# A change to a kernel

A Trainium2 kernel in Tile. Each change is traced through the code before it is run; then its result is given, and at the end why.

## The inputs

From the reference program:

~~~python
D_MODEL = 1024
BATCH = 1
SEQ = 512
DEPTH = 1
HEAD_DIM = 64
FOX_HEADS = 8
MOBA_HEADS = 8
FOX_WIDTH = FOX_HEADS * HEAD_DIM
MOBA_WIDTH = MOBA_HEADS * HEAD_DIM
ROPE_DIM = HEAD_DIM // 4
ROPE_THETA = 500000.0
FOX_Q_BLOCK = 128
FOX_FORGET_BIAS = 2.0
MOBA_BLOCK = 256
MOBA_TOPK = 3
MOBA_Q_CHUNK = 32
RMS_EPS = 1e-6
IN_SPLITS = (FOX_WIDTH, FOX_WIDTH, FOX_WIDTH, FOX_WIDTH,
             MOBA_WIDTH, MOBA_WIDTH, MOBA_WIDTH, MOBA_WIDTH,
             D_MODEL, D_MODEL, FOX_HEADS)
IN_WIDTH = 4 * FOX_WIDTH + 4 * MOBA_WIDTH + 2 * D_MODEL + FOX_HEADS
kernel_name = "fox_moba_gated_hybrid"
_drawn_inputs = setup_inputs
def setup_inputs(seed: int = 0) -> dict:
    key = jax.random.key(seed)
    ks = jax.random.split(key, 12)
    f32 = jnp.float32
    x = jax.random.normal(ks[0], (BATCH, SEQ, D_MODEL), f32)
    norm_g = 1.0 + 0.02 * jax.random.normal(ks[1], (DEPTH, D_MODEL), f32)
    w_in = jax.random.normal(ks[2], (DEPTH, D_MODEL, IN_WIDTH), f32) * D_MODEL ** -0.5
    b_f = FOX_FORGET_BIAS + 0.1 * jax.random.normal(ks[3], (DEPTH, FOX_HEADS), f32)
    b_gate = 0.02 * jax.random.normal(ks[4], (DEPTH, 2, D_MODEL), f32)
    fox_q_g = 1.0 + 0.02 * jax.random.normal(ks[5], (DEPTH, HEAD_DIM), f32)
    fox_k_g = 1.0 + 0.02 * jax.random.normal(ks[6], (DEPTH, HEAD_DIM), f32)
    moba_q_g = 1.0 + 0.02 * jax.random.normal(ks[7], (DEPTH, HEAD_DIM), f32)
    moba_k_g = 1.0 + 0.02 * jax.random.normal(ks[8], (DEPTH, HEAD_DIM), f32)
    w_fox = jax.random.normal(ks[9], (DEPTH, FOX_WIDTH, D_MODEL), f32) * FOX_WIDTH ** -0.5
    w_moba = jax.random.normal(ks[10], (DEPTH, MOBA_WIDTH, D_MODEL), f32) * MOBA_WIDTH ** -0.5
    w_out = jax.random.normal(ks[11], (DEPTH, D_MODEL, D_MODEL), f32) * D_MODEL ** -0.5
    return {"x": x, "norm_g": norm_g, "w_in": w_in, "b_f": b_f, "b_gate": b_gate,
            "fox_q_g": fox_q_g, "fox_k_g": fox_k_g, "moba_q_g": moba_q_g,
            "moba_k_g": moba_k_g, "w_fox": w_fox, "w_moba": w_moba, "w_out": w_out}
def setup_inputs(seed=0):
    import zlib
    import numpy as np
    out = dict(_drawn_inputs(seed))
    spreads = {}
    factors = {'norm_g': 8.0,
     'b_f': 6.431,
     'b_gate': 8.0,
     'fox_q_g': 8.0,
     'fox_k_g': 8.0,
     'moba_q_g': 8.0,
     'moba_k_g': 8.0}
    for name, (base, spread) in spreads.items():
        noise = np.random.default_rng([zlib.crc32(name.encode()), seed]).standard_normal(out[name].shape)
        drawn = base * np.exp(spread * noise) if base else spread * noise
        out[name] = __import__('jax').numpy.asarray(drawn.astype(out[name].dtype))
    for name, factor in factors.items():
        out[name] = (out[name] * factor).astype(out[name].dtype)
    return out
~~~

## The kernel

This version passes the check below. Parts that the changes do not touch are left out, as marked.

~~~python
from contextlib import ExitStack
import concourse.bass as bass
import concourse.tile as tile
from concourse import mybir
from concourse._compat import with_exitstack
F32 = mybir.dt.float32
F32R = mybir.dt.float32r
AF = mybir.ActivationFunctionType
OP = mybir.AluOpType
AX = mybir.AxisListType
P = 128
S = 512
D = 1024
NT = S // P
KT = D // P
HD = 64
CW = 256
EPS = 1e-6
NEG = -3.0e38
WARM = 9
WR = 4
C_NG, C_BG, C_FQ, C_FK, C_MQ, C_MK, C_BF, C_GQ, C_GK, C_END = 0, 8, 24, 25, 26, 27, 28, 36, 52, 68
@with_exitstack
def fox_moba_kernel(ctx: ExitStack, tc, xT, x, w_in, w_fl, w_fox, w_moba, w_out, cst, rope, out):
    nc = tc.nc
    V, A, G, T = nc.vector, nc.scalar, nc.gpsimd, nc.tensor
    con = ctx.enter_context(tc.tile_pool(name="con", bufs=1))
    sb = ctx.enter_context(tc.tile_pool(name="sb", bufs=1))
    dr = ctx.enter_context(tc.tile_pool(name="dr", bufs=1, space=bass.MemoryType.DRAM))
    ps = ctx.enter_context(tc.tile_pool(name="ps", bufs=1, space=bass.MemoryType.PSUM))
    stage = {}
    def enter(name):
        if stage:
            stage.pop("guard").__exit__(None, None, None)
        stage["guard"] = tc.tile_pool(name=name, bufs=1, reuse_waits="tile")
        stage["pool"] = stage["guard"].__enter__()
    def t2(tag, bufs, name, shape=(P, 512), dt=F32):
        pool = stage["pool"] if tag in ("qs", "pt", "pc", "ys") else sb
        return pool.tile(list(shape), dt, name=name, tag=tag, bufs=bufs)
    def pst(tag, bufs, name):
        return ps.tile([P, 512], F32, name=name, tag=tag, bufs=bufs)
# ... lines 42 to 45 left out
    XT, RAW = {}, {}
    def first_loads():
        def xt(eng, k):
            XT[k] = t2("y", 15, f"xt{k}")
            eng.dma_start(out=XT[k], in_=xT[:, k, :])
        def w(k0, k1):
            hf = k0 // 4
            if hf not in RAW:
                RAW[hf] = sb.tile([P, 4, CW], F32, name=f"wr_fqa{hf}", tag="wr", bufs=WR)
            nc.sync.dma_start(out=RAW[hf][:, k0 - 4 * hf:k1 - 4 * hf], in_=w_in[0, :, k0:k1, :])
# ... lines 56 to 73 left out
    warm = t2("u", 4, "warm", (P, P), dt=F32R)
    V.memset(warm.bitcast(F32), 0.0)
    wsc = t2("u", 4, "wsc", (P, 2))
# ... lines 77 to 81 left out
    G.memset(ones, 1.0)
    G.affine_select(ident, ones, pattern=[[1, P]], compare_op=OP.is_equal, fill=0.0,
                    base=0, channel_multiplier=-1)
    G.affine_select(triU, ones, pattern=[[1, P]], compare_op=OP.is_ge, fill=0.0,
                    base=0, channel_multiplier=-1)
    G.memset(mask, 0.0)
    G.affine_select(mask[:, 384:512], mask[:, 384:512], pattern=[[-1, P]], compare_op=OP.is_ge,
                    fill=NEG, base=0, channel_multiplier=1)
    def last_on(engine):
        return next(i for i in reversed(nc.cur_bb.bb.instructions) if i.engine == engine)
    def behind(engine=mybir.EngineType.DVE):
        return tc.issue_after(last_on(engine))
    Gh = con.tile([P, KT, S], F32R, name="Gh")
    Gl = con.tile([P, KT, S], F32R, name="Gl")
    Z = {}
    def split_x(*ks):
        for k in ks:
            Z[k] = [stage["pool"].tile([P, S], F32R, name=f"Z{hl}{k}") for hl in "hl"]
            for c in (slice(0, 256), slice(256, S)) if k == 0 else (slice(0, S),):
                xt = XT[k][:, c]
                zh, zl = (z[:, c] for z in Z[k])
                A.activation(zh, xt, AF.Copy, scale=col(C_NG + k))
# ... lines 104 to 115 stand in the diff
        nc.sync.dma_start(out=raw, in_=w_in[c0 // CW, :, 4 * hf:4 * hf + 4, :])
        hi, lo = split(raw, CW, f"{name}{hf}")
        f = wfl[:, 4 * hf:4 * hf + 4, :]
        A.activation(hi[:, :, CW:264], f, AF.Copy)
        V.tensor_tensor(out=lo[:, :, CW:264], in0=f, in1=hi[:, :, CW:264].bitcast(F32), op=OP.subtract)
        chunks.setdefault(name, []).append((hi, lo))
    def first_split(hf, between):
        raw = RAW[hf]
        hi = sb.tile([P, 4, 264], F32R, name=f"wh_fqa{hf}", tag="wh", bufs=4)
        lo = sb.tile([P, 4, 264], F32R, name=f"wl_fqa{hf}", tag="wl", bufs=4)
        for q, xs in enumerate(between):
            k = slice(2 * q, 2 * q + 2) if hf else slice(max(q, 2 * q - 2), max(q + 1, 2 * q))
            if hf == 0 and q < 2:
                with behind():
                    V.tensor_copy(hi[:, k, :CW], raw[:, k])
            else:
                A.activation(hi[:, k, :CW], raw[:, k], AF.Copy)
            with behind():
                V.tensor_tensor(out=lo[:, k, :CW], in0=raw[:, k], in1=hi[:, k, :CW].bitcast(F32), op=OP.subtract)
            split_x(*xs)
        chunks.setdefault("fqa", []).append((hi, lo))
    COLS = {}
    off = 0
    for nm in ("fq", "fk", "fv", "fz", "mq", "mk", "mv", "mz"):
        for hfn in ("a", "b"):
            COLS[nm + hfn] = off
            off += CW
    for nm in ("ga", "gb"):
# ... lines 144 to 156 stand in the diff
                preps[done["preps"]]()
# ... lines 158 to 163 stand in the diff
            group(name)
            return
        if name == "WO":
            group_o()
            return
        w, n, cnt = ((w_fox, int(name[2]), 1) if name[:2] == "wf" else (w_moba, int(name[2]), 1) if name[:2] == "wm"
# ... lines 170 to 180 stand in the diff
    mm = con.tile([P, NT], F32, name="mm")
    r = con.tile([P, NT], F32, name="r")
    e2 = con.tile([P, NT], F32, name="e2")
    mh = con.tile([P, 8], F32, name="mh")
    def x_stats():
        G.memset(mh, -0.5)
        for t in range(NT):
            for hf in range(2):
                xt = t2("u", 4, f"x{t}{hf}") if t == NT - 1 else t2("y", 15, f"x{t}{hf}")
                nc.sync.dma_start(out=xt, in_=x[t * P:(t + 1) * P, hf * 512:(hf + 1) * 512])
                A.activation(xt, xt, AF.Square, accum_out=ms2[:, t, hf:hf + 1])
        V.tensor_add(mm, ms2[:, :, 0], ms2[:, :, 1])
        V.tensor_scalar(mm, mm, 1.0 / D, EPS, op0=OP.mult, op1=OP.add)
        V.tensor_scalar(e2, mm, EPS, None, op0=OP.mult)
        G.tensor_tensor(out=r, in0=mm, in1=mh[:, :NT], op=OP.pow)
    rbc = con.tile([P, S], F32, name="rbc")
    def norm_row():
# ... lines 198 to 200 left out
        A.activation(rbc, p, AF.Copy)
    def normalise(*ks):
        for k in ks:
            V.scalar_tensor_tensor(XT[k], XT[k], col(C_NG + k), rbc, op0=OP.mult, op1=OP.mult)
            A.activation(Gh[:, k, :], XT[k], AF.Copy)
            V.tensor_tensor(out=Gl[:, k, :], in0=XT[k], in1=Gh[:, k, :].bitcast(F32), op=OP.subtract)
    HT = S // 2
    S_dram = [dr.tile([4, P, 4, HT], F32, name=f"s_dram{hl}") for hl in "hl"]
    S_AT = {"S3": 0, "S2": 1, "S1": 2, "S4": 3}
    SB = []
    def make_sums(k):
        def tl(tag, dt=F32):
            return t2("y", 15, f"sum_{tag}", dt=dt)
# ... lines 214 to 216 left out
        s3, s2, s1, s4 = f0[:, 0:HT], f0[:, HT:S], f1[:, 0:HT], f1[:, HT:S]
        for o, x, y, op in ((s3, a[:, 0:HT], a[:, HT:S], OP.subtract), (s1, a[:, HT:S], b[:, HT:S], OP.add),
                            (s2, s1, a[:, 0:HT], OP.subtract), (s4, b[:, 0:HT], s2, OP.subtract)):
            V.tensor_tensor(out=o, in0=x, in1=y, op=op)
        for i, f in enumerate((f0, f1)):
            hl = [tl("sh", F32R), tl("sl", F32R)]
            A.activation(hl[0], f, AF.Copy)
            V.tensor_tensor(out=hl[1], in0=f, in1=hl[0].bitcast(F32), op=OP.subtract)
            out.extend((d[2 * i:2 * i + 2, :, k, :].rearrange("s p t -> p s t"),
                        t.bitcast(F32).rearrange("p (s t) -> p s t", t=HT)) for d, t in zip(S_dram, hl))
# ... lines 227 to 230 left out
    def load_sums():
        for i in range(4):
            SB.append([stage["pool"].tile([P, 4, HT], F32R, name=f"S{i}{hl}") for hl in "hl"])
            for d, t in zip(S_dram, SB[i]):
                nc.gpsimd.dma_start(out=t.bitcast(F32), in_=d[i])
    def left(what, k):
        if what[0] == "S":
            return [x[:, k] for x in SB[S_AT[what]]]
        t, kk = int(what[1]) - 1, 4 * (int(what[2]) - 1) + k
        return [x[:, kk, t * HT:(t + 1) * HT] for x in (Gh, Gl)]
# ... lines 241 to 246 left out
    def unit_mm(p, name, t, hfs=(0, 1), first=True, last=True):
        n = 264 if name == "fka" else CW
        for hf in hfs:
            hi, lo = chunks[name][hf]
            for k in range(4):
                kk = 4 * hf + k
                st = slice(t * P, (t + 1) * P)
                T.matmul(p[:, :n], Gh[:, kk, st], hi[:, k, :n], start=(kk == 0), stop=False)
                T.matmul(p[:, :n], Gh[:, kk, st], lo[:, k, :n], start=False, stop=False)
                T.matmul(p[:, :n], Gl[:, kk, st], hi[:, k, :n], start=False, stop=(kk == KT - 1))
    def evac_qk(p, name, t):
        if name not in QN:
            QN[name] = sb.tile([P, NT, CW], F32, name=f"qn_{name}", tag="qk", bufs=4)
        A.activation(QN[name][:, t, :], p[:, :CW], AF.Copy)
        if name == "fka":
            V.scalar_tensor_tensor(xf[:, t, :], p[:, CW:264], r[:, t:t + 1], col(C_BF, 8),
                                   op0=OP.mult, op1=OP.add)
        if t % 2:
            norm_qk(name, slice(t - 1, t + 1))
            if name[0] == "m":
                do_rope(name, slice(t - 1, t + 1))
    def norm_qk(name, ts):
        qn = QN[name][:, ts, :]
        sq = t2("u", 4, "sq", (P, 2, CW))
        ss = sb.tile([P, 2, 4], F32, name="ss", tag="ss", bufs=4)
        ff = sb.tile([P, 2, 4], F32, name="ff", tag="ff", bufs=4)
        A.activation(sq, qn, AF.Square)
        V.tensor_reduce(out=ss, in_=sq.rearrange("p t (h d) -> p t h d", d=HD), axis=AX.X, op=OP.add)
        if name in ("fqa", "fka"):
            V.scalar_tensor_tensor(ss, ss, 1.0 / HD, e2[:, ts, None].to_broadcast([P, 2, 4]), op0=OP.mult, op1=OP.add)
        else:
            V.tensor_scalar(ss, ss, 1.0 / HD, EPS, op0=OP.mult, op1=OP.add)
        f2 = ff.rearrange("p t h -> p (t h)")
        G.tensor_tensor(out=f2, in0=ss.rearrange("p t h -> p (t h)"), in1=mh, op=OP.pow)
        q3 = qn.rearrange("p t (h d) -> p (t h) d", d=HD)
        G.tensor_tensor(out=q3, in0=q3, in1=f2[:, :, None].to_broadcast([P, 8, HD]), op=OP.mult)
    def evac_v(p, name, t):
        if name not in VT:
            VT[name] = sb.tile([P, NT, 4, P], F32R, name=f"v_{name}", tag="v", bufs=2)
        v = VT[name]
        pv = p[:, :CW].rearrange("p (h d) -> p h d", d=HD)
        A.activation(v[:, t, :, 0:HD], pv, AF.Copy)
        V.tensor_tensor(out=v[:, t, :, HD:P], in0=pv, in1=v[:, t, :, 0:HD].bitcast(F32), op=OP.subtract)
# ... lines 290 to 302 left out
    def do_rope(name, ts):
# ... lines 304 to 307 left out
        G.tensor_tensor(out=ra, in0=qn[:, :, :, 0:16],
                        in1=tab[:, ts, None, 0:16].to_broadcast([P, 2, 4, 16]), op=OP.mult)
        G.tensor_tensor(out=rb[:, :, :, 0:8], in0=qn[:, :, :, 8:16],
                        in1=tab[:, ts, None, 16:24].to_broadcast([P, 2, 4, 8]), op=OP.mult)
        G.tensor_tensor(out=rb[:, :, :, 8:16], in0=qn[:, :, :, 0:8],
                        in1=tab[:, ts, None, 24:32].to_broadcast([P, 2, 4, 8]), op=OP.mult)
        G.tensor_tensor(out=qn[:, :, :, 0:16], in0=ra, in1=rb, op=OP.add)
    def first_qk(name, tags):
        banks = [pst(tg, n, f"{name}_{i}") for i, (tg, n) in enumerate(tags)]
        n = 264 if name == "fka" else CW
        for kk in range(KT):
            hi, lo = chunks[name][kk // 4]
            k = kk % 4
            for t in range(NT):
                st = slice(t * P, (t + 1) * P)
                T.matmul(banks[t][:, :n], Z[kk][0][:, st], hi[:, k, :n], start=(kk == 0), stop=False)
                T.matmul(banks[t][:, :n], Z[kk][0][:, st], lo[:, k, :n], start=False, stop=False)
                T.matmul(banks[t][:, :n], Z[kk][1][:, st], hi[:, k, :n], start=False, stop=(kk == KT - 1))
# ... lines 326 to 335 left out
    def tr_mm(p, name, c):
        cc = slice(c * P, (c + 1) * P)
        for hf in range(2):
            hi, lo = chunks[name][hf]
            for k in range(4):
                kk = 4 * hf + k
                gh, gl = Z[kk] if name[0] == "f" else (Gh[:, kk, :], Gl[:, kk, :])
                T.matmul(p, hi[:, k, cc], gh, start=(kk == 0), stop=False)
                T.matmul(p, hi[:, k, cc], gl, start=False, stop=False)
                T.matmul(p, lo[:, k, cc], gh, start=False, stop=(kk == KT - 1))
    ZS = {}
    def unit_z(name, c):
        def go():
            p = (tp if name == "fzb" else pj)(f"pz_{name}{c}")
            tr_mm(p, name, c)
            z = t2("y", 15, f"zs_{name}{c}")
            s = t2("y", 15, "sg") if name == "mzb" else t2("u", 4, "sg")
            if name[0] == "f":
                V.tensor_tensor(out=z, in0=p, in1=rbc, op=OP.mult)
                A.activation(s, z, AF.Tanh, scale=0.5)
                V.scalar_tensor_tensor(z, s, 1.0, z, op0=OP.add, op1=OP.mult)
            else:
                A.activation(s, p, AF.Tanh, scale=0.5)
                V.scalar_tensor_tensor(z, s, 1.0, p, op0=OP.add, op1=OP.mult)
            ZS[name[0], 2 * (name[2] == "b") + c] = z
        return go
    LR = con.tile([64, S], F32R, name="LR")
    KLt, Q2t = {}, {}
    def zero_kl():
        for o in range(2):
            Q2t[o] = stage["pool"].tile([P, S], F32R, name=f"Q2{o}")
        for b in range(2):
            for o in range(2):
                KLt.setdefault(o, []).append(stage["pool"].tile([P, S], F32R, name=f"KL{o}{b}"))
        for o in range(2):
            rows = slice(HD, P) if o == 0 else slice(0, HD)
            for tl in KLt[o] + [Q2t[o]]:
                G.memset(tl[rows, :].bitcast(F32), 0.0)
    FG = []
    def forget_exp():
# ... lines 376 to 378 left out
        V.tensor_scalar(na, f2, -1.0, None, op0=OP.mult)
        V.tensor_tensor(out=na, in0=na, in1=f2, op=OP.min)
        A.activation(e, na, AF.Exp)
    def forget():
# ... lines 383 to 386 left out
        V.tensor_scalar(d, e, 2.0, None, op0=OP.add)
        V.reciprocal(d, d)
        V.tensor_tensor(out=s, in0=e, in1=d, op=OP.mult)
        V.tensor_tensor(out=s2, in0=s, in1=s, op=OP.mult)
        V.tensor_scalar(acc, s2, 1.0 / 17, None, op0=OP.mult)
        for k in (15, 13, 11, 9, 7, 5, 3):
            V.scalar_tensor_tensor(acc, acc, 1.0 / k, s2, op0=OP.add, op1=OP.mult)
        V.scalar_tensor_tensor(acc, acc, 1.0, s, op0=OP.add, op1=OP.mult)
        V.tensor_scalar(lf, f2, 0.0, None, op0=OP.min)
        V.scalar_tensor_tensor(lf, acc, -2.0, lf, op0=OP.mult, op1=OP.add)
        l3 = lf.rearrange("p (t h) -> p t h", h=8)
        V.memset(pre[:, 0, :], 0.0)
        for t in range(1, NT):
            V.tensor_tensor(out=pre[:, t, :], in0=pre[:, t - 1, :], in1=l3[:, t - 1, :], op=OP.add)
# ... lines 401 to 406 left out
        V.tensor_scalar(c8, pc[:, :n].rearrange("p (t h) -> p t h", h=8), 8.0, None, op0=OP.mult)
        V.tensor_copy(ch, c8)
        V.tensor_tensor(out=cl, in0=c8, in1=ch.bitcast(F32), op=OP.subtract)
        c4 = t2("u", 4, "c4", (P, NT, 64))
        V.memset(c4[:, :, 0:16], 1.0)
        V.memset(c4[:, :, 48:64], 1.0)
        V.tensor_copy(c4[:, :, 16:24], ch.bitcast(F32))
        V.tensor_copy(c4[:, :, 24:32], cl.bitcast(F32))
        V.tensor_scalar(c4[:, :, 32:40], ch.bitcast(F32), -1.0, None, op0=OP.mult)
        V.tensor_scalar(c4[:, :, 40:48], cl.bitcast(F32), -1.0, None, op0=OP.mult)
        pl = tp("p_LR")
        for t in range(NT):
            T.transpose(pl[:64, t * P:(t + 1) * P], c4[:, t, :], ident)
        A.activation(LR, pl[:64, :], AF.Copy)
    def moba_begin():
        for o in range(2):
# ... lines 423 to 435 stand in the diff
    R_dram = dr.tile([16, NT, P], F32, name="r_dram")
    def attn_group(br, half, gq, gk):
        fox = br == "f"
        qn, kn = QN[f"{br}q{half}"], QN[f"{br}k{half}"]
        hb = 4 * (half == "b") + (0 if fox else 8)
        last = br + half == "mb"
        direct = br + half != "fa"
        st = {}
        def Tr(pr):
            def go():
                pq, pk = tp("p_qT"), tp("p_kT")
                for t in range(NT):
                    T.transpose(pq[:, t * P:(t + 1) * P], qn[:, t, pr * P:(pr + 1) * P], ident)
                for t in range(NT):
                    T.transpose(pk[:, t * P:(t + 1) * P], kn[:, t, pr * P:(pr + 1) * P], ident)
                for o in range(2):
                    h = 2 * pr + o
                    me, ot = (slice(0, HD), slice(HD, P)) if o == 0 else (slice(HD, P), slice(0, HD))
                    qs = t2("qs", 4, "QS", dt=F32R)
                    kh = t2("qs", 4, "KH", dt=F32R)
                    kl = KLt[o][pr]
                    A.activation(qs[me, :], pq[me, :], AF.Copy, scale=gq[me, :])
                    V.scalar_tensor_tensor(qs[ot, :], pq[me, :], gq[me, :], qs[me, :].bitcast(F32),
                                           op0=OP.mult, op1=OP.subtract)
                    A.activation(kh[me, :], pk[me, :], AF.Copy, scale=gk[me, :])
                    if direct:
                        A.activation(kh[ot, :], pk[me, :], AF.Copy, scale=gk[me, :])
                    else:
                        nc.scalar.dma_start(out=kh[ot, :].bitcast(F32), in_=kh[me, :].bitcast(F32))
                    V.scalar_tensor_tensor(kl[me, :], pk[me, :], gk[me, :], kh[me, :].bitcast(F32),
                                           op0=OP.mult, op1=OP.subtract)
                    q2 = qs
                    if fox:
                        q2 = Q2t[o]
                        lr = slice(HD, HD + 4) if o == 0 else slice(0, 4)
# ... lines 471 to 473 left out
                        if direct:
# ... lines 475 to 477 left out
                    st[h] = (qs, kh, kl, q2)
            return go
        def Aa(h):
            def go():
                qs, kh, kl, q2 = st[h]
                hh = hb + h
                pts = []
                for i in range(NT):
                    n = P * (i + 1)
                    lg = pst("lg", 2, "lg")
                    qt = slice(i * P, (i + 1) * P)
                    T.matmul(lg[:, :n], qs[:, qt], kh[:, :n], start=True, stop=False)
                    T.matmul(lg[:, :n], q2[:, qt], kl[:, :n], start=False, stop=True)
                    pt = stage["pool"].tile([P, n], F32, name=f"p{i}", tag=f"p{i}", bufs=2)
                    V.tensor_tensor_reduce(pt, lg[:, :n], mask[:, 512 - n:512], -0.125, 3.0e38,
                                           op0=OP.add, op1=OP.min, accum_out=mkn[:, hh, i:i + 1])
                    A.activation(pt, pt, AF.Exp, bias=mkn[:, hh, i:i + 1], scale=-1.0,
                                 accum_out=rs[:, hh, i:i + 1])
                    pts.append(pt)
                st[h] = pts
# ... lines 498 to 505 left out
        def sums_out(pr):
# ... lines 507 to 509 left out
            rt = sb.tile([8, P], F32, name="rinv_t", tag="rinv_t", bufs=1)
            A.activation(rt, p[:8, :P], AF.Copy, scale=0.5)
            A.dma_start(out=R_dram[h0:h0 + 2].rearrange("h t p -> (h t) p"), in_=rt)
        def sums_in(pr):
            rb = st["r", pr] = (t2("u", 4, "rinv_bc") if last and pr else
                                stage["pool"].tile([P, S], F32, name="rinv_bc", tag="rinv_bc", bufs=1))
# ... lines 516 to 518 left out
        def Bb(h):
            def go():
                pts, vt = st[h], VT[f"{br}v{half}"]
# ... lines 522 to 525 left out
                def spl(p, n):
                    tag, w, bufs = ("pt", 512, 4) if n == 512 else ("pc", 256, 2)
                    hi = t2(tag, bufs, "pth", (P, w), F32R)
                    lo = t2(tag, bufs, "ptl", (P, w), F32R)
                    A.activation(hi[:, :n], p[:, :n], AF.Copy)
                    V.tensor_tensor(out=lo[:, :n], in0=p[:, :n], in1=hi[:, :n].bitcast(F32), op=OP.subtract)
                    return hi, lo
                def pvm(j, hl, c0, n, start, stop):
                    T.matmul(pv[:, P * j:P * j + n], vt[:, j, h, :], hl[0][:, c0:c0 + n], start=start, stop=False)
                    T.matmul(pv[:, P * j:P * j + n], vt[:, j, h, :], hl[1][:, c0:c0 + n], start=False, stop=stop)
# ... lines 536 to 553 left out
                if o == 0:
                    st["y", pr] = t2("u", 4, "ypair") if last and pr else t2("ys", 1, "ypair")
                y = st["y", pr]
                me, ot = (slice(0, HD), slice(HD, P)) if o == 0 else (slice(HD, P), slice(0, HD))
                sh = t2("u", 4, "ysh")
                A.activation(sh[me, :], pv[ot, :], AF.Copy)
                V.tensor_tensor(out=y[me, :], in0=pv[me, :], in1=sh[me, :], op=OP.add)
                if o == 0:
                    sums_out(pr)
                elif pr:
                    sums_in(1)
            return go
        def Yp(pr):
# ... lines 567 to 580 stand in the diff
    def br_mm(p, name, br, c):
        hi, lo = chunks[name][0]
        cc = slice(c * P, (c + 1) * P)
        for k in range(4):
            yh, yl = Y[br, k]
            T.matmul(p, hi[:, k, cc], yh, start=(k == 0), stop=False)
            T.matmul(p, hi[:, k, cc], yl, start=False, stop=False)
            T.matmul(p, lo[:, k, cc], yh, start=False, stop=(k == 3))
    def unit_f(i, c):
        def go():
            j = 2 * i + c
            p = pj(f"pf{j}")
            br_mm(p, f"wf{i}", "f", c)
            if j == 0:
                f = sb.tile([P, 4, S], F32, name="f03", tag="v", bufs=2)
                FS[0], FS[1] = f[:, 0:2, :], f[:, 2:4, :]
            elif j in (4, 6):
                FS[j // 2] = sb.tile([P, 2, S], F32, name=f"f{j}", tag="qk", bufs=4)
            A.activation(FS[i][:, c, :], p, AF.Copy)
        return go
    SG = {}
# ... lines 602 to 609 stand in the diff
        def sub(o, a, b):
            V.tensor_tensor(out=o, in0=a, in1=b, op=OP.subtract)
        def load(key, nm, hf):
            def go():
                R[key] = sb.tile([P, 4, CW], F32, name=f"wr_{nm}{hf}", tag="wr", bufs=WR)
                nc.sync.dma_start(out=R[key], in_=w_in[COLS[nm] // CW, :, 4 * hf:4 * hf + 4, :])
            return go
        def prep(n):
            def go():
                if n == 1:
                    sub(R["11"], R["12"], R["11"])
                    sub(R["12"], R["22"], R["12"])
                elif n == 3:
                    sub(R["12"], R["22"], R["11"])
                elif n == 5:
                    sub(R["21"], R["21"], R["12"])
                key = ("11", "12", "21", "12", "11", "21", "22")[n]
                B[n] = split(R[key], CW, f"{name}{n}")
            return go
        for key, nm, hf, last in (("11", wa, 0, 4), ("12", wb, 0, 5), ("22", wb, 1, 6), ("21", wa, 1, 5)):
            loads.append((load(key, nm, hf), base + last))
        preps.extend(prep(n) for n in range(7))
        def product(n):
            what, b = PRODUCTS[n]
            if n < 3:
                st[b] = pst(("pj", "tp", "tp")[b - 1], (2, 3, 3)[b - 1], f"pb{b}_{name}")
            p = st[b]
            hi, lo = B[n]
            for c in range(2):
                o = p[:, c * HT:(c + 1) * HT]
                cc = slice(c * P, (c + 1) * P)
                for k in range(4):
# ... lines 642 to 645 left out
                    T.matmul(o, lo[:, k, cc], lh, start=False, stop=(k == 3), skip_group_check=True)
        def two(a):
            return a.rearrange("p (c t) -> p c t", t=HT)
        def keep(n, b):
            st["e", n] = stage["pool"].tile([P, S], F32, name=f"e{n}_{name}", tag="e", bufs=3)
            A.activation(st["e", n], st[b], AF.Copy)
        def add(u, half, n, b):
            V.tensor_tensor(out=u[:, :, half * HT:(half + 1) * HT], in0=two(st[b]), in1=two(st["e", n]), op=OP.add)
        def evac(n):
            if n == 0:
                if ga or i == 0:
                    u = [sb.tile([P, 2, S], F32, name=f"u{name}{q}", tag="qk", bufs=4) for q in range(2)]
                else:
                    v4 = sb.tile([P, 4, S], F32, name=f"u{name}", tag="v", bufs=2)
                    u = [v4[:, 0:2, :], v4[:, 2:4, :]]
                st["u"] = u
                keep(1, 1)
            elif n == 1:
                keep(3, 3)
            elif n == 2:
                add(st["u"][0], 0, 1, 2)
            elif n == 3:
                keep(2, 1)
            elif n == 4:
                add(st["u"][1], 1, 3, 1)
            elif n == 5:
                add(st["u"][0], 1, 2, 3)
# ... lines 673 to 692 stand in the diff
                if q == 0:
                    A.activation(u[:, c, :], u[:, c, :], AF.Sigmoid, bias=col(bg + j0 + c))
                else:
                    A.activation(u[:, c, 0:HT], two(st[1])[:, c, :], AF.Sigmoid, bias=col(bg + j0 + c))
                    A.activation(u[:, c, HT:S], u[:, c, HT:S], AF.Sigmoid, bias=col(bg + j0 + c))
            if ga:
                f = FS[j0 // 2]
                V.tensor_tensor(out=f, in0=u, in1=f, op=OP.mult)
            else:
                SG[j0 // 2] = u
        def unit(n):
            def go():
# ... lines 705 to 713 left out
    def merge_a(i, c):
        if True:
# ... lines 716 to 719 left out
            V.tensor_tensor(out=u, in0=p, in1=u, op=OP.mult)
            V.tensor_tensor(out=u, in0=u, in1=FS[i][:, c, :], op=OP.add)
    def merge_b(i, c):
        if True:
            j = 2 * i + c
            u = SG[i][:, c, :]
            n = HT if j < 4 else S
            tiles = [stage["pool"].tile([P, S], F32R, name=f"mg{j}{q}", tag="mg", bufs=6) if i % 2
                     else t2("y", 15, f"mg{j}{q}", dt=F32R) for q in range(n // HT)]
            mh_, ml_ = (tiles[0][:, 0:HT], tiles[0][:, HT:S]) if j < 4 else tiles
            A.activation(mh_, u[:, 0:n], AF.Copy)
            V.tensor_tensor(out=ml_, in0=u[:, 0:n], in1=mh_.bitcast(F32), op=OP.subtract)
            MG[j] = (mh_, ml_)
    O_AT = {"S3": (0, HT), "S1": (0, 0), "S2": (4, 0), "S4": (4, HT)}
    def so(what, hl):
        k, c = O_AT[what]
        return (Gh, Gl)[hl][:, k:k + 4, c:c + HT]
    SF = {}
    def sum_o(m, what):
        a, b = SG[m], SG[m + 2]
        x, y, op = {"S1": (a[:, :, HT:S], b[:, :, HT:S], OP.add), "S2": (SF.get((m, "S1")), a[:, :, 0:HT], OP.subtract),
                    "S4": (b[:, :, 0:HT], SF.get((m, "S2")), OP.subtract),
                    "S3": (a[:, :, 0:HT], a[:, :, HT:S], OP.subtract)}[what]
        f = SF[m, what] = stage["pool"].tile([P, S], F32, name=f"so_{what}{m}", tag="sf", bufs=4).rearrange("p (k t) -> p k t", t=HT)
        V.tensor_tensor(out=f, in0=x, in1=y, op=op)
    def parts_o(m, what):
        f = SF[m, what]
        hi, lo = (so(what, q)[:, 2 * m:2 * m + 2, :] for q in range(2))
        A.activation(hi, f, AF.Copy)
        V.tensor_tensor(out=lo, in0=f, in1=hi.bitcast(F32), op=OP.subtract)
    O_PRODUCTS = (("A11", "11", 1), ("A12", "21", 2), ("S4", "22", 4), ("S3", "T3", 3), ("S2", "T2", 1),
                  ("S1", "T1", 1), ("A22", "T4", 3))
    def group_o():
        R, B, b, e = {}, {}, {}, {}
        base = len(preps)
        def src(key, c):
# ... lines 756 to 761 left out
        def load(key, c, pool=sb):
            tag, bufs = ("wr", WR) if pool is sb else ("wx", 4)
            R[key, c] = pool.tile([P, 4, CW], F32, name=f"wr_o{key}{c}", tag=tag, bufs=bufs)
            nc.sync.dma_start(out=dst(key, c), in_=src(key, c))
        def minus(key, c, plus):
            A.activation(R[key, c], R[key, c], AF.Copy, scale=-1.0)
            G.dma_start(out=dst(key, c), in_=src(plus, c), accum_op=OP.add)
        def sub(key, c, x, y):
            V.tensor_tensor(out=wide(R[key, c]), in0=wide(R[x, c]), in1=wide(R[y, c]), op=OP.subtract)
        def prep(n, c):
            def go():
                key = ("11", "21", "22", "12", "22", "11", "21")[n]
                if (n, c) == (2, 0):
                    hi, lo = (stage["pool"].tile([P, 4, CW], F32R, name=f"w{q}_o{n}{c}") for q in "hl")
                else:
                    hi, lo = (sb.tile([P, 4, 264], F32R, name=f"w{q}_o{n}{c}", tag=f"w{q}", bufs=4) for q in "hl")
                A.activation(wide(hi), wide(R[key, c]), AF.Copy)
                V.tensor_tensor(out=wide(lo), in0=wide(R[key, c]), in1=wide(hi).bitcast(F32), op=OP.subtract)
                B[n, c] = [wide(t).rearrange("p (n k c) -> p n k c", n=2, c=CW) for t in (hi, lo)]
                if n == 0:
                    minus("11", c, "12")
            return go
        for key in ("11", "21"):
            for c in range(2):
                loads.append((lambda key=key, c=c: load(key, c), base + 13))
        groups["prep"] = lambda n, cs=(0, 1): [prep(n, c)() for c in cs]
        def late_loads():
            for key in ("22", "12"):
                for c in range(2):
                    load(key, c, stage["pool"])
            for c in range(2):
                minus("12", c, "22")
        def left_o(what, k, t):
            if what[0] == "S":
                return [so(what, q)[:, k, t * P:(t + 1) * P] for q in range(2)]
            t0 = HT * (int(what[1]) - 1) + t * P
            return [z[:, t0:t0 + P] for z in MG[4 * (int(what[2]) - 1) + k]]
        def product(n):
            what, _, at = O_PRODUCTS[n]
# ... lines 801 to 805 left out
            for t, c in ((0, slice(0, 2)),) + (((1, slice(0, 1)), (1, slice(1, 2))) if at == 3 else ((1, slice(0, 2)),)):
                o = b[at][t + c.start].rearrange("p (n c) -> p n c", n=2)[:, 0:c.stop - c.start, :]
                for k in range(4):
                    hi, lo = B[n, k // 2]
# ... lines 810 to 812 left out
                    T.matmul(o, gh, lo[:, c, r, :], start=False, stop=False, skip_group_check=True)
                    T.matmul(o, gl, hi[:, c, r, :], start=False, stop=(k == 3), skip_group_check=True)
        def keep(at, tq, cq):
            e[at] = sb.tile([P, 2, S], F32, name=f"eo{at}", tag="qk", bufs=4)
            for t in range(2):
                if at == 3 and t:
                    for c in range(2):
                        A.activation(e[at][:, t, c * CW:(c + 1) * CW], b[at][t + c][:, :CW], AF.Copy)
                else:
                    A.activation(e[at][:, t, :], b[at][t], AF.Copy)
                t0 = tq * HT + t * P
                G.dma_start(out=e[at][:, t, :], in_=x[t0:t0 + P, cq * 512:(cq + 1) * 512], accum_op=OP.add)
        def result(bb, ee, tq, cq, parts=1):
            for t in range(2):
                o = t2("u", 4, "ot")
                t0 = tq * HT + t * P
                n = 512 // (parts if t else 1)
                for c in range(0, 512, n):
                    V.tensor_tensor(out=o[:, c:c + n], in0=b[bb][t + 1][:, :n] if c else b[bb][t][:, :n], in1=e[ee][:, t, c:c + n], op=OP.add)
                    eng = nc.scalar if c == 0 else nc.sync
                    eng.dma_start(out=out[t0:t0 + P, cq * 512 + c:cq * 512 + c + n], in_=o[:, c:c + n])
# ... lines 834 to 837 left out
                result(2, 1, 0, 0)
            elif n == 2:
                keep(4, 0, 1)
            elif n == 3:
                keep(3, 1, 1)
            elif n == 4:
                b[6] = b[1]
                keep(6, 1, 0)
            elif n == 5:
                pass
            else:
                result(3, 6, 1, 0, 2)
        groups["out"] = result
# ... lines 851 to 858 stand in the diff
    def units(name):
        k = name[:2]
        if k[0] == "G":
            return groups[name]
        if k == "wf":
            return [unit_f(int(name[2]), c) for c in range(2)]
        if k == "wm":
            i = int(name[2])
            return [unit_m(i, c) if i % 2 == 0 else (lambda c=c: merge_a(i, c)) for c in range(2)]
        if k[1] == "z":
            return [unit_z(name, c) for c in range(2)]
        return [unit(name, t) for t in range(4)]
    def filler(names):
        res = []
        for nm in names:
            for n, u in enumerate(units(nm)):
                def go(i=first_prep[nm] + (n if nm[0] == "G" else 0), u=u):
                    pump(i)
                    u()
                res.append(go)
        return res
# ... lines 880 to 889 left out
    def seq(names):
        for u in filler(names):
# ... lines 892 to 895 left out
    load_fl("fka", COLS["fka"], 0)
    load_fl("fka", COLS["fka"], 1)
    b1 = first_qk("fqa", (("pj", 2), ("pj", 2), ("lg", 2), ("lg", 2)))
    x_stats()
    for t in range(NT):
        evac_qk(b1[t], "fqa", t)
    norm_row()
    b2 = first_qk("fka", (("tp", 3), ("tp", 3), ("tp", 3), ("pv", 1)))
    for t in range(NT):
        evac_qk(b2[t], "fka", t)
    forget_exp()
    pump(0)
    fz = filler(["fza", "fzb"])
    for k, u in enumerate(fz):
        u()
        if k < 3:
            normalise(*range(3 * k, min(3 * k + 3, 8)))
    forget()
    seq(["fva"])
    enter("attention")
# ... lines 916 to 924 stand in the diff
        nxt = []
        def following(n=n, nxt=nxt):
            br, half, cq, ck = plan[n + 1][:4]
            if n == 1:
                moba_begin()
            nxt.extend(attn_group(br, half, col(cq), col(ck)))
            nxt[0][0]()
        fill = filler(plan[n][4])
        if n == 0:
            for k in range(4):
                store = []
                at = 3 * k
                def with_sums(u=fill[at], k=k, store=store):
                    u()
                    with tc.issue_after(last_on(mybir.EngineType.DVE)):
                        store.append(make_sums(k))
                def with_store(u=fill[at + 1], store=store):
                    u()
                    store[0]()
                fill[at], fill[at + 1] = with_sums, with_store
        inter(body + ([following] if n < 3 else []) + tail, fill)
        if n < 3:
            at = 2
            body, tail = nxt[1][:at] + gate + nxt[1][at:], nxt[2]
            gate = nxt[3]
# ... lines 950 to 956 stand in the diff
            gate[0]()
    seq(["wm0", "wm2", "GB1"])
    enter("end")
    groups["WO"]()
    prep, product, evac, sub, result = (groups[k] for k in ("prep", "product", "evac", "sub", "out"))
    m1, m3 = filler(["wm1"]), filler(["wm3"])
    if True:
        m1[0]()
        prep(0)
        m1[1]()
        for what in ("S1", "S2", "S4", "S3"):
            sum_o(0, what)
# ... lines 969 to 973 left out
        prep(1)
        prep(2, (0,))
# ... lines 976 to 985 left out
        with behind():
            prep(2, (1,))
# ... lines 988 to 991 left out
        prep(3)
# ... lines 993 to 998 left out
        prep(4)
        product(3)
        evac(3)
        with behind():
            parts_o(1, "S1")
            prep(5)
# ... lines 1005 to 1008 left out
        prep(6)
# ... lines 1010 to 1015 left out
def _layout(inputs):
# ... lines 1017 to 1019 left out
    x = a["x"].reshape(S, D)
# ... lines 1021 to 1024 left out
    cst[:, C_FQ] = np.tile(a["fox_q_g"].reshape(HD), 2)
    cst[:, C_FK] = np.tile(a["fox_k_g"].reshape(HD), 2)
    for c, cg, nm in ((C_MQ, C_GQ, "moba_q_g"), (C_MK, C_GK, "moba_k_g")):
# ... lines 1028 to 1032 left out
    ang = (np.arange(S, dtype=f)[:, None] * inv[None, :]).astype(f)
# ... lines 1034 to 1036 left out
    def pack(w):
        k, n = w.shape[0] // P, w.shape[1] // CW
        return w.reshape(k, P, n, CW).transpose(2, 1, 0, 3)
    d = {
        "xT": x.T.reshape(KT, P, S).transpose(1, 0, 2), "x": x, "w_in": pack(w_in[:, :6144]),
# ... lines 1042 to 1046 left out
_OUTS = [((S, D), "float32")]
def kernel(**inputs):
# ... lines 1049 to 1055 left out
    for name, a in _layout(inputs).items():
        arrays[f"in_{name}_dram"] = a
        args.append(nc.dram_tensor(f"in_{name}_dram", a.shape, _mybir.dt.from_np(a.dtype), kind="ExternalInput").ap())
    for i, (shape, dtype) in enumerate(_OUTS):
        dt = _mybir.dt.from_np(_np.dtype(dtype))
        args.append(nc.dram_tensor(f"out_{i}_dram", shape, dt, kind="ExternalOutput").ap())
# ... lines 1062 to 1064 left out
    return r.results[0]["out_0_dram"].reshape(1, S, D)
~~~

## The check

Each version is built for the chip and then run in the instruction-level simulator with its race detector on. The run must end, and the outputs must be finite and agree with the reference within bounds. A version can fail by a data race, a semaphore race, a deadlock, NaN or inf, wrong values, a read of memory that it has not written, or a refusal by the build. The simulator fills memory that was never written with NaN and refuses most reads of bytes that still belong to an earlier tile. Tile gives a tile its slot at its first write; tiles of one tag take their slots in the order in which the code first writes them, while other ready work may be reordered; a deadlock over slots is found when the kernel is built.

## Change 1, to the kernel above

~~~diff
--- before.py
+++ after.py
@@ -104,12 +104,11 @@
                 with behind():
                     V.scalar_tensor_tensor(zl, xt, col(C_NG + k), zh.bitcast(F32), op0=OP.mult, op1=OP.subtract)
     chunks = {}
-    def split(src, n, name, half=False):
+    def split(src, n, name):
         hi = sb.tile([P, 4, 264], F32R, name=f"wh_{name}", tag="wh", bufs=4)
         lo = sb.tile([P, 4, 264], F32R, name=f"wl_{name}", tag="wl", bufs=4)
         A.activation(hi[:, :, 0:n], src, AF.Copy)
-        for eng, q in ((V, slice(0, 2)), (G, slice(2, 4))) if half else ((V, slice(0, 4)),):
-            eng.tensor_tensor(out=lo[:, q, 0:n], in0=src[:, q], in1=hi[:, q, 0:n].bitcast(F32), op=OP.subtract)
+        V.tensor_tensor(out=lo[:, :, 0:n], in0=src, in1=hi[:, :, 0:n].bitcast(F32), op=OP.subtract)
         return hi, lo
     def load_fl(name, c0, hf):
         raw = sb.tile([P, 4, CW], F32, name=f"wr_{name}{hf}", tag="qk", bufs=4)
@@ -144,13 +143,13 @@
         for i in range(4):
             COLS[f"{nm}{i}"] = off
             off += CW
-    HALF = [False]
     loads, preps, first_prep = [], [], {}
+    direct = {}
     done = {"loads": 0, "preps": 0}
     def pump(i):
         while True:
             j = done["loads"]
-            if j < len(loads) and (j < WR or loads[j - WR][1] < done["preps"]):
+            if j < len(loads) and (loads[j][1] <= i + 5 if j in direct else j < WR or loads[j - WR][1] < done["preps"]):
                 loads[j][0]()
                 done["loads"] += 1
             elif done["preps"] < len(preps) and done["preps"] <= i + 3:
@@ -158,6 +157,26 @@
                 done["preps"] += 1
             else:
                 return
+    def by_transfer(name, hf, src):
+        pair = []
+        third = len(direct) % 3 == 2 and name[:2] != "wf"
+        def rows(t):
+            return t.rearrange("p a b -> p (a b)")[:, 0:1024]
+        def tile_(hl):
+            if third:
+                return rows(sb.tile([P, 4, CW], F32R, name=f"w{hl}_{name}{hf}", tag="wr", bufs=WR))
+            return rows(sb.tile([P, 4, 264], F32R, name=f"w{hl}_{name}{hf}", tag=f"w{hl}", bufs=4))
+        def load():
+            pair.append(tile_("h"))
+            G.dma_start(out=pair[0], in_=src.rearrange("p k c -> p (k c)"))
+        def prep():
+            pair.append(tile_("l"))
+            A.activation(pair[1], pair[0].bitcast(F32), AF.Copy, scale=-1.0)
+            G.dma_start(out=pair[1], in_=src.rearrange("p k c -> p (k c)"), accum_op=OP.add)
+            chunks.setdefault(name, []).append([t.rearrange("p (k c) -> p k c", c=CW) for t in pair])
+        direct[len(loads)] = name
+        loads.append((load, len(preps)))
+        preps.append(prep)
     def stream(name):
         first_prep[name] = len(preps)
         if name[0] == "G":
@@ -170,11 +189,14 @@
                      else (w_in, COLS[name] // CW, 2))
         for hf in range(cnt):
             raw = {}
+            if name[0] in "mw" or name[2:] == "b" and name != "fzb":
+                by_transfer(name, hf, w[n, :, 4 * hf:4 * hf + 4, :])
+                continue
             def load(hf=hf, raw=raw):
                 raw[0] = sb.tile([P, 4, CW], F32, name=f"wr_{name}{hf}", tag="wr", bufs=WR)
                 nc.sync.dma_start(out=raw[0], in_=w[n, :, 4 * hf:4 * hf + 4, :])
             def prep(hf=hf, raw=raw):
-                chunks.setdefault(name, []).append(split(raw[0], CW, f"{name}{hf}", HALF[0] and name[1] in "qkvz"))
+                chunks.setdefault(name, []).append(split(raw[0], CW, f"{name}{hf}"))
             loads.append((load, len(preps)))
             preps.append(prep)
     ms2 = con.tile([P, NT, 2], F32, name="ms2")
@@ -423,13 +445,7 @@
             rows = slice(HD, HD + 32) if o == 0 else slice(0, 32)
             for tl in KLt[o]:
                 G.memset(tl[rows, :].bitcast(F32), 0.0)
-    Y, YM = {}, {}
-    def y_parts(br, gp, y):
-        yh = t2("y", 15, f"yh{br}{gp}", dt=F32R)
-        yl = t2("y", 15, f"yl{br}{gp}", dt=F32R)
-        A.activation(yh, y, AF.Copy)
-        V.tensor_tensor(out=yl, in0=y, in1=yh.bitcast(F32), op=OP.subtract)
-        Y[br, gp] = (yh, yl)
+    Y = {}
     mkn = con.tile([P, 16, 4], F32, name="negm")
     rs = con.tile([P, 16, 4], F32, name="rsum")
     ri = con.tile([P, 16, 4], F32, name="rinv")
@@ -567,14 +583,14 @@
             def go():
                 y = st["y", pr]
                 gp = 2 * (half == "b") + pr
+                yh = t2("y", 15, f"yh{br}{gp}", dt=F32R)
+                yl = t2("y", 15, f"yl{br}{gp}", dt=F32R)
                 zr = st["r", pr]
-                if not fox:
-                    ym = YM[gp] = t2("y", 15, f"ym{gp}")
-                    V.tensor_tensor(out=ym, in0=y, in1=zr, op=OP.mult)
-                    return
                 G.tensor_tensor(out=zr, in0=ZS[br, gp], in1=zr, op=OP.mult)
                 V.tensor_tensor(out=y, in0=y, in1=zr, op=OP.mult)
-                y_parts(br, gp, y)
+                A.activation(yh, y, AF.Copy)
+                V.tensor_tensor(out=yl, in0=y, in1=yh.bitcast(F32), op=OP.subtract)
+                Y[br, gp] = (yh, yl)
             return go
         return ([Tr(0)], [Aa(0), Aa(1), Tr(1), Bb(0), Aa(2), Bb(1), Yp(0), Aa(3)], [Bb(2), Bb(3)], [Yp(1)])
     FS, MG = {}, {}
@@ -602,8 +618,8 @@
     PRODUCTS = (("A11", 1), ("S3", 3), ("A12", 2), ("S2", 1), ("S1", 1), ("A22", 3), ("S4", 1))
     groups = {}
     def group(name):
-        ga, gz, i = name[1] == "A", name[1] == "Z", int(name[2])
-        wa, wb = ("mza", "mzb") if gz else (f"g{'a' if ga else 'b'}{i}", f"g{'a' if ga else 'b'}{i + 2}")
+        ga, i = name[1] == "A", int(name[2])
+        wa, wb = (f"g{'a' if ga else 'b'}{i}", f"g{'a' if ga else 'b'}{i + 2}")
         st = {}
         R, B = {}, {}
         base = len(preps)
@@ -673,20 +689,7 @@
                 finish(0)
             else:
                 finish(1)
-        def finish_z(q):
-            u = st["u"][q]
-            for c in range(2):
-                s = t2("u", 4, "sg")
-                for h in ((slice(0, S),) if q == 0 else (slice(0, HT), slice(HT, S))):
-                    z = two(st[1])[:, c, :] if q and h.start == 0 else u[:, c, h]
-                    A.activation(s[:, h], z, AF.Tanh, scale=0.5)
-                    V.scalar_tensor_tensor(u[:, c, h], s[:, h], 1.0, z, op0=OP.add, op1=OP.mult)
-                ym = YM[2 * q + c]
-                G.tensor_tensor(out=ym, in0=u[:, c, :], in1=ym, op=OP.mult)
-                y_parts("m", 2 * q + c, ym)
         def finish(q):
-            if gz:
-                return finish_z(q)
             u, j0 = st["u"][q], 2 * i + 4 * q
             bg = C_BG + (0 if ga else 8)
             for c in range(2):
@@ -851,8 +854,8 @@
         groups["product"], groups["evac"] = product, evac
         groups["sub"] = lambda *key: [sub(key[0], c, *key[1:]) for c in range(2)]
         groups["WO"] = late_loads
-    order = ["fqa", "fka", "fza", "fzb", "fva", "fqb", "fkb", "fvb", "mqa", "mka", "mva", "mqb", "mkb", "mvb", "wf0", "wf1", "wf2", "wf3",
-             "GZ0", "GA0", "GA1", "GB0", "wm0", "wm2",
+    order = ["fqa", "fka", "fza", "fzb", "fva", "fqb", "fkb", "fvb", "mqa", "mka", "mva", "mza", "mqb", "mkb", "mvb", "mzb", "wf0", "wf1", "wf2", "wf3",
+             "GA0", "GA1", "GB0", "wm0", "wm2",
              "GB1", "wm1", "wm3", "WO"]
     for nm in order[2:]:
         stream(nm)
@@ -916,9 +919,9 @@
     zero_kl()
     rope_tables()
     plan = (("f", "a", C_FQ, C_FK, ["fqb", "fkb", "fvb", "mqa"]),
-            ("f", "b", C_FQ, C_FK, ["mka", "mva", "mqb"]),
-            ("m", "a", C_MQ, C_MK, ["mkb", "mvb"]),
-            ("m", "b", C_MQ, C_MK, ["wf0", "wf1", "wf2"]))
+            ("f", "b", C_FQ, C_FK, ["mka", "mva", "mza"]),
+            ("m", "a", C_MQ, C_MK, ["mqb", "mkb", "mvb"]),
+            ("m", "b", C_MQ, C_MK, ["mzb", "wf0", "wf1", "wf2"]))
     head, body, tail, gate = attn_group("f", "a", col(C_FQ), col(C_FK))
     head[0]()
     for n in range(4):
@@ -950,7 +953,7 @@
     seq(["wf3"])
     enter("gates")
     load_sums()
-    fill = filler(["GZ0", "GA0", "GA1", "GB0"])
+    fill = filler(["GA0", "GA1", "GB0"])
     for n, u in enumerate(fill):
         u()
         if n == 2:
~~~

### Trace

**1. Hunks in order.**
- `split` loses `half`. Its low part is now always one DVE subtract (tags `wh`, `wl`, 4 slots each).
- `HALF` goes, `direct` arrives, and `pump` loads a direct entry when its prep index is at most `i + 5`.
- `by_transfer` is new: GpSimd DMA into an F32R high tile, ACT negation, accumulating DMA into the low tile. Every third pair, `wf` names apart, takes tag `wr` (`WR = 4`) instead of `wh`/`wl`.
- `stream` routes `m*`, `w*` and `*b` names (not `fzb`) through it.
- `YM`/`y_parts` go and `Yp` is uniform. `gz`/`finish_z` go.
- `order`, `plan` and the gate fill swap `GZ0` for `mza`/`mzb` units.

**2. Are the new operands legal and the shapes right?** `rows` flattens 4*264 = 1056 columns, or 1024 for `wr`, and keeps 1024. The source `[P,4,256]` is 1024 contiguous elements in the `pack` layout. The view `(k c)` with c=256 gives `[P,4,256]`, and every direct name uses n = CW. The Trainium skill's DMA page ties both casting and accumulating DMAs to GpSimd, and says a float32r destination always casts; both DMAs are issued on `G`. It does not say how the two combine. Values should be hi = round(w), lo = w - hi. The chain DMA, ACT, DMA goes through tracked tiles, so Tile orders it.

**3. Name `direct` inside `attn_group`.** `direct = br + half != "fa"` is local to that function; `pump` and `by_transfer` see the dict. No clash.

**4. Is `ZS["m", gp]` written before `Yp` reads it?** `mza` is filled in plan 1 and read in plan 2. `mzb` is the first two of 8 fill units in plan 3, and `Yp(0)` is eighth of 11 body items. `inter` is left out, but an even spread puts `mzb` first. `following` in plan 2 needs 8 of 12 fill units and stands tenth of 12, which also fits.

**5. Tag `y`, 15 slots.** At `Yp(0)` of "mb": fox parts 8, moba parts of pairs 0 and 1 are 4, new parts 2, `zs` for pair 3 is 1: total 15. `Yp(1)` of "mb" runs as `gate[0]()` after `wf3`, when the 8 fox tiles are dead. It fits exactly.

**6. Numbering of preps.** fza, fzb, fva are 0–5. Direct halves fqb…mzb are 6–27, and wf0–3 are 28–31. GA0 is 32–38, GA1 39–45, GB0 46–52, wm0 53, wm2 54, GB1 55–61, wm1 62, wm3 63. Loads: wf3 is 31, GA0 32–35, GA1 36–39, GB0 40–43, wm0 44, wm2 45, GB1 46–49, wm1 50, wm3 51, WO 52–55. Direct counts at the call: wm0 26, wm2 27, wm1 28, wm3 29. Since 26 % 3 = 29 % 3 = 2, wm0 and wm3 use `wr` for both tiles.

**7. First trips of `pump`.** `pump(2)` loads fqb0 and fqb1 into `wh` before fva is split. Live: fzb two, fqb two, then fva is a fifth and sixth. fva waits for the fzb matmuls, which need nothing of fva. This is a delay, not a cycle.

**8. Middle trip, `pump(8)`.** `wh`: fkb1, fvb0, mqa0, mqa1 = 4. `wr`: fkb0 and fvb1, high and low = 4. The scheme balances here because preps reach `i + 3` and loads `i + 5`.

**9. GB0 to wm0.** `wr` first writes run: wm0 high (`pump(48)`), GB1 "11" and "12" (`pump(49)`), wm0 low (`pump(50)`), then "22" and "21". The last two wait for wm0's tiles. wm0's units need GB0's `SG` and the moba parts, not GB1, so they can run and release both slots. That overcommit resolves.

**10. Last trip, wm3.** `pump(58)` loads wm3 high into `wr` (63 <= 63). After prep 61, `loads[48][1]` = 61 < 62 admits load 52, WO "11" c0, and `loads[49][1]` = 60 admits load 53, "11" c1. `pump(59)` runs prep 62, then `loads[50][1]` = 62 < 63 admits load 54, "21" c0. `wr` now holds wm3 high, 11c0, 11c1, 21c0: four of four. Load 55 fails on 63 < 63. `pump(60)` runs prep 63, whose ACT write is the first write of wm3 low, a fifth `wr` tile.

**11. Can any of the four be released first?**
- wm3 high is read by wm3's units through `br_mm`, which also reads wm3 low. Not before.
- `R["11", c]` is read again in `prep(5)` and `R["21", c]` in `prep(6)`, by `key = ("11", "21", "22", "12", "22", "11", "21")[n]`.

So wm3 low needs at least `prep(5)`.

**12. Can `prep(5)` run without wm3?** It allocates `wh`, 4 slots, behind `prep(0)` 2, `prep(1)` 2, (2,1), `prep(3)` 2, `prep(4)` 2. `product(0)` needs `MG[0..3]` and can free two, but (1,1) comes before (2,1) and (3,0), and its source is load 55, "21" c1, which `pump(60)` admits only after prep 63, so it stands behind wm3 low on `wr`. Beyond that, for (3,1) one of these must go:
- `prep(1)`'s tiles need `product(1)`, "A12", which reads `MG[4..7]`. `MG[6]` and `MG[7]` come from `merge_b(3, c)` on the wm3 result.
- (2,1) needs `product(2)`, "S4", whose k = 2, 3 come from `b = SG[3]`, merged by wm3.
- (3,0) needs `product(3)`, whose k = 2, 3 read (3,1) as `B[n, k // 2]`.

(1,1) and (2,1) lead back to wm3, while (1,0) and (3,0) are read only for k = 0, 1 and need neither `MG[6]` nor (3,1); what holds `prep(5)` is (1,1), which stands ahead of it on `wh` and waits for load 55, behind wm3 low. The place where `sum_o(1, …)` is called is left out, but its input must be the merged `SG[3]` for the product to be right. The cycle closes: wm3 low, `wr` slot, `prep(5)`, (1,1) ahead of it on `wh`, load 55, wm3 low.

**13. Does reordering escape it?** Tiles of one tag are first written in code order, so 11c0, 11c1 and 21c0 precede wm3 low on every schedule. The old `j - WR` rule counted one `wr` slot per load. A third pair now takes two, and load 54 is admitted against wm1's entry, which holds no `wr` slot.

**14. Weighing.** The cast-accumulate DMA remains a smaller uncertainty about values or a build refusal. The slot cycle is certain on every order and is met while building. The forecast is a deadlock over `wr` at wm3's low tile.

Verdict before the run: it deadlocks (chance of passing: 5 in 100).

### Result

The version deadlocked.

~~~text
DeadlockException: Deadlock detected!
Tile wl_wm30_4685 (needed by I-4686, InstActivation from kernel.py::174) is waiting for a slot of tag 'wr' of pool 'sb' (bufs=4); all of that tag's slots are held by wh_wm30_4619, wr_o110_4625, wr_o111_4627, wr_o210_4658.
If the tiles on a line above must be live at the same time, raise bufs= for their tag or give some of them another tag.
  line 1065, in kernel: with _tile.TileContext(nc, schedule_with_timeline_sim=True) as tc:
~~~

## Trying a fix

Steps 10 to 12 found this fault. The waiting tile `wl_wm30_4685` is wm3's low tile, fifth on `wr` behind `wh_wm30_4619`, `wr_o110_4625`, `wr_o111_4627` and `wr_o210_4658`. Repair: keep wm3 off `wr`, using `wh`/`wl`, the tags of its two parts before the change.

~~~diff
--- before.py
+++ after.py
@@ -160,5 +160,5 @@
     def by_transfer(name, hf, src):
         pair = []
-        third = len(direct) % 3 == 2 and name[:2] != "wf"
+        third = len(direct) % 3 == 2 and name[:2] != "wf" and name != "wm3"
         def rows(t):
             return t.rearrange("p a b -> p (a b)")[:, 0:1024]
~~~

With wm3 off `wr`, the four WO tiles "11" and "21" are all that the tag holds there. The new risk lies in `wh`: wm3's high tile comes between GB1's parts 5 and 6 and waits for an earlier product, a delay rather than a cycle. At the end `wh` holds wm1, wm3 and two `prep(0)` tiles, as before the change. A value fault of the accumulating DMA may still be hidden. Chance of passing: 77 in 100.

The patched version passed the check.

The run confirms the cause: with wm3 off `wr` the build ends and the check passes, though the patched version was not run on a chip. The patch cures the fault for the check. wm3 still loads by transfer and no order is added; given up is only its place in the every-third rule, so its pair takes `wh`/`wl` slots. wm0 still puts two tiles on `wr`, and that resolves as step 9 says.

## Why change 1 failed

The rule is in the code and in the check: `WR = 4` slots, given in order of first write, so a tile never gets a slot if every holder can be released only after that tile is used. Before the change, `stream` staged every load outside the `G` groups and `WO` in one raw `wr` tile, freed by `split`, with its pair on `wh`/`wl`.

On a chip. The build stops while the instructions are being ordered, so no program exists and nothing reaches a chip.

The trace in hindsight. Steps 10 to 12 decided it, and the message bears out the holders and the waiter of step 10.

Step 4 rested on the left-out `inter`. The place of `sum_o(1, …)` in step 12 is also left out, though its input is fixed by the printed `sum_o`.

The doubt in steps 2 and 14 about the cast and accumulating DMAs into F32R is settled for builder and simulator: the patched version keeps them for every name that the change routed through `by_transfer`, wm3 included. It also keeps the `y` count of step 5.

To carry over. When a weight stream is changed so that some entries take two slots of a shared tag and others none, recount that tag at each such entry, the last ones included, against an admission rule written for one slot per load, and follow what each holder waits for before it is released.
